# A change to a kernel

A Trainium2 kernel in raw Bass. Each change is traced through the code before it is run; then its result is given, and at the end why.

## The inputs

From the reference program:

~~~python
D_MODEL = 2048
BATCH = 1
SEQ = 128
DEPTH = 1
DEC_BATCH = 1
DEC_SEQ = 512
PAST_LEN = 128
GRID_W = 64
HEAD_DIM = 128
GQA_Q_HEADS = D_MODEL // 256
GQA_KV_HEADS = GQA_Q_HEADS // 4
GQA_GROUP = GQA_Q_HEADS // GQA_KV_HEADS
DIFF_HEADS = D_MODEL // 512
DIFF_V_DIM = 2 * HEAD_DIM
GQA_Q_W = GQA_Q_HEADS * HEAD_DIM
GQA_KV_W = GQA_KV_HEADS * HEAD_DIM
DIFF_QK_W = DIFF_HEADS * 2 * HEAD_DIM
DIFF_V_W = DIFF_HEADS * DIFF_V_DIM
GATE_W = 2 * D_MODEL
PROJ_W = GQA_Q_W + 2 * GQA_KV_W + 2 * DIFF_QK_W + DIFF_V_W + GATE_W
Q_BLOCK = 128
ROPE_THETA = 10000.0
ROPE_PAIRS_PER_AXIS = HEAD_DIM // 4
PEER_HEADS = 8
PEER_N_KEYS = 128
PEER_N_EXPERTS = PEER_N_KEYS * PEER_N_KEYS
PEER_QUERY_DIM = 256
PEER_HALF = PEER_QUERY_DIM // 2
PEER_TOPK = 16
PEER_TOKEN_BLOCK = 128
NORM_EPS = 1e-6
kernel_name = "hybrid_gqa_diffattn_peer_diffusion_step"
~~~

The reference program's inputs, by name, type and shape:

~~~text
x_prompt: float32 [1, 128, 2048]
x_sample: float32 [1, 512, 2048]
c: float32 [1, 2048]
cache_gqa_k: float32 [1, 1, 128, 2, 128]
cache_gqa_v: float32 [1, 1, 128, 2, 128]
cache_diff_k: float32 [1, 1, 128, 4, 2, 128]
cache_diff_v: float32 [1, 1, 128, 4, 256]
c_ctx: float32 [2048]
w_ada: float32 [1, 2048, 12288]
b_ada: float32 [1, 12288]
norm1_g: float32 [1, 2048]
norm2_g: float32 [1, 2048]
w_in: float32 [1, 2048, 8704]
q_norm_g: float32 [1, 128]
k_norm_g: float32 [1, 128]
lambda_q1: float32 [1, 128]
lambda_k1: float32 [1, 128]
lambda_q2: float32 [1, 128]
lambda_k2: float32 [1, 128]
diff_subln_g: float32 [1, 256]
w_branch_a: float32 [1, 1024, 2048]
w_branch_b: float32 [1, 1024, 2048]
w_out: float32 [1, 2048, 2048]
peer_w_query: float32 [1, 2048, 2048]
peer_sub_keys: float32 [1, 8, 2, 128, 128]
peer_u: float32 [1, 16384, 2048]
peer_v: float32 [1, 16384, 2048]
final_norm_g: float32 [2048]
~~~

## The kernel

This version passes the check below. Parts that the changes do not touch are left out, as marked.

~~~python
import math
from contextlib import ExitStack, contextmanager
import numpy as np
import concourse.bass as bass
from concourse import mybir
D = 2048
SEQ = 128
DEC_SEQ = 512
PAST = 128
GRID_W = 64
HD = 128
QH, KVH, DH = 8, 2, 4
VD = 2 * HD
P = 128
KT = D // P
NB = (SEQ + DEC_SEQ) // P
SB = DEC_SEQ // P
CH = 512
# ... lines 19 to 26 left out
ADA_CH, QKV_CH, DCH = 6 * D // CH, ZW // CH, D // CH
GROUP = (1, 1, SB - 1)
ATT_BLOCKS = (1, SB)
WS = 3
HALF = KT // 2 * CH
# ... lines 32 to 37 left out
U_BR = (QKV_CH, U_QKV[1] + SB * QKV_CH, U_QKV[1] + SB * QKV_CH + 6 * DCH)
U_OUT = tuple(u + 4 * DCH * g for u, g in zip(U_BR, GROUP))
U_QRY = tuple(u + DCH * g for u, g in zip(U_OUT, GROUP))
T_O = (NB, NB + 3, NB + 6)
T_M = tuple(t + g for t, g in zip(T_O, GROUP))
T_H = tuple(t + g for t, g in zip(T_M, GROUP))
EPS = 1e-6
# ... lines 45 to 47 left out
PH, NK, TOPK = 8, 128, 16
STEPS = NB * PH
RINGS = (4, 8)
STEP0 = (0, PH, 2 * PH)
class Chain:
    def __init__(self, eng, sem):
        self.eng, self.sem, self.base, self.k = eng, sem, 0, 0
    def link(self, ins):
        ins.then_inc(self.sem, 1)
        self.k += 1
        self.eng.wait_ge(self.sem, self.base + self.k)
# ... lines 59 to 65 left out
        self.base, self.k = start + n * per, 0
def build(nc, I, O):
# ... lines 68 to 70 left out
    mod = nc.dram_tensor("mod_rows", (2, 6 * D), f32).ap()
# ... lines 72 to 77 left out
    xs = I["x_sample"].rearrange("a (b p) d -> (a b) p d", p=P)
    xp = I["x_prompt"].rearrange("a (b p) d -> (a b) p d", p=P)
# ... lines 80 to 99 left out
    with ctx:
# ... lines 101 to 107 left out
        zt_f = sb("zt", [P, NB * CH])
# ... lines 109 to 111 left out
        small = sb("small", [P, 96])
# ... lines 113 to 116 left out
        A1 = SB * D
        G0 = WS * HALF
        W0 = 0
        def ac(lo, n):
            return act[:, lo:lo + n]
        def bg(lo, n):
            return big[:, lo:lo + n]
        def zn(lo, n):
            return zone[:, lo:lo + n]
# ... lines 126 to 131 left out
        w = bg(W0, WS * HALF).rearrange("p (s k n) -> p s k n", s=WS, k=KT // 2)
        zt = zt_f[:, :].rearrange("p (b n) -> p b n", b=NB)
        acc, hcur = bg(G0 + 4 * D, D), bg(G0 + 5 * D, D)
        a0 = tiles(ac(0, SB * D))
        hT = (tiles(bg(G0, D)), a0[:, :, 0:P], a0[:, :, P:SB * P])
        wide = tiles(ac(0, GROUP[2] * D))
        oT = (tiles(ac(A1, D)), tiles(ac(A1, D)), tiles(ac(A1, GROUP[2] * D)))
        mT = (tiles(ac(A1 + D, D)), tiles(ac(A1 + D, D)), wide)
# ... lines 140 to 146 stand in the diff
        onat, tmp4, subg = zn(0, D), zn(D, DH * VD), zn(D + DH * VD, VD)
        QZ, QT = A1, A1 + NB * CH + 2 * CH
        sc2, rep = wk(0, 256), wk(256, 256)
        vals, valsi = wk(512, 32), wk(544, 32).bitcast(u32)
        cand, cand2 = wk(576, 256), wk(832, 256)
        candi, top = wk(1088, 16).bitcast(u32), wk(1104, 16)
        hl = wk(1120, 32).bitcast(u32)
# ... lines 154 to 159 left out
        def slot(g, j):
            return bg((G0 if g < 2 else W0) + (j % RINGS[g // 2]) * D, D)
# ... lines 162 to 165 left out
        mm_done, bank_free = sem("mm_done"), sem("bank_free")
        t_done, t_free = sem("t_done"), sem("t_free")
        cond_in, cond_sig, cond_ready = sem("cond_in"), sem("cond_sig"), sem("cond_ready")
        bada_in, ada_mm, ada_free, ada_out = sem("bada_in"), sem("ada_mm"), sem("ada_free"), [sem(f"ada_out{i}") for i in range(3)]
        nrm = [dict(x=[sem(f"n{s}_x{i}") for i in range(2)], row=sem(f"n{s}_row"), h=sem(f"n{s}_h"))
               for s in range(3)]
        nrm = [dict(nrm[k], base=base, again=again) for k, base, again in ((0, NB, 0), (0, NB + 1, 1), (1, NB + 2, 0), (2, 0, 0))]
        nrm_ms, nrm_rs, h2_out = sem("norm_ms"), sem("norm_rs"), sem("h2_out")
        qk_tab, qn_ms, qn_rs, zo_ready = sem("qk_tab"), sem("qn_ms"), sem("qn_rs"), sem("zo_ready")
        zo_out = [sem(f"zo_out{b}") for b in range(NB)]
# ... lines 176 to 181 left out
        grp = [dict(nat=[sem(f"g{s}_nat{i}") for i in range(2)], gates=sem(f"g{s}_gates_free"), zt=sem(f"g{s}_zt_used"),
                    br=sem(f"g{s}_br_ready"), br_st=[sem(f"g{s}_br_st{i}") for i in range((1, 3)[s])],
                    g1=sem(f"g{s}_g1"), xt=[sem(f"g{s}_xt{i}") for i in range((1, 3)[s])], ou=sem(f"g{s}_ou_ready"),
# ... lines 185 to 199 left out
        QKV_STEPS = {0: 0, 3: 1, 5: 2, 7: 3}
# ... lines 201 to 203 left out
        def _(sp):
            final_row = I["final_norm_g"].rearrange("(a n) -> a n", a=1).to_broadcast([P, D])
            def half(n, i, step, ap):
                sp.wait_ge(w_free, n + 1 + i * step)
                sp.nop(nofuse=True)
                sp.dma_start(w[:, n % WS], ap).then_inc(w_in_sem[n % WS], 16)
            def part(t, h, at):
                return t[:, h * (KT // 2):(h + 1) * (KT // 2), ds(at, CH)]
            with sp.Fori(0, ADA_CH // 3) as i:
                for j in range(6):
                    half(j, i, 6, part(w_ada, j % 2, i * (3 * CH) + (j // 2) * CH))
            half(H_QKV[0], 0, 0, part(w_in, 0, 0))
            half(H_QKV[0] + 1, 0, 0, part(w_in, 1, 0))
# ... lines 217 to 236 stand in the diff
                if p:
# ... lines 238 to 245 stand in the diff
                    if c + 1 < QKV_CH:
                        for j in range(2):
                            half(H_QKV[p] + 2 * (c + 1) + j, 0, 0, part(w_in, j, (c + 1) * CH))
# ... lines 249 to 261 stand in the diff
                for t in range(T):
                    if t >= 2:
                        sp.wait_ge(a["kt"], 3 * (t - 1))
                    at = QB + (t % 2) * NKH * HD
                    blk = t if p else SB
                    cache = t == SB
                    sp.dma_start(bg(at, KVH * HD), ckg if cache else zs[blk, :, KG0:VG0]).then_inc(a["kn"][t % 2], 16)
                    sp.dma_start(bg(at + KVH * HD, 2 * DH * HD), ckd if cache else zs[blk, :, KD0:VD0]).then_inc(a["kn"][t % 2], 16)
                    sp.dma_start(bg(VB + t * VW, KVH * HD), cvg if cache else zs[blk, :, VG0:QD0]).then_inc(a["v"], 16)
                    sp.dma_start(bg(VB + t * VW + KVH * HD, DH * VD), cvd if cache else zs[blk, :, VD0:ZW]).then_inc(a["v"], 16)
                sp.dma_start(subg, I["diff_subln_g"].to_broadcast([P, VD])).then_inc(a["v"], 16)
                if p == 0:
                    for dst, lo, n in ((nkg, KG0, KVH * HD), (nvg, VG0, KVH * HD), (nkd, KD0, 2 * DH * HD), (nvd, VD0, DH * VD)):
                        sp.dma_start(dst, zs[SB, :, lo:lo + n]).then_inc(kv_out, 16)
                sp.wait_ge(a["kt"], 3 * T)
                for b in range(blocks):
# ... lines 278 to 280 left out
                    sp.dma_start(bg(QB, QH * HD), zs[blk, :, QG0:KG0]).then_inc(a["q"], 16)
                    sp.dma_start(bg(QB + QH * HD, QH * HD), zs[blk, :, QD0:KD0]).then_inc(a["q"], 16)
# ... lines 283 to 285 left out
                sp.wait_ge(a["o"], p + blocks)
                sp.dma_start(osd[blk], onat).then_inc(a["st"], 16)
            for g in range(3):
                n, G, s, R = GROUP[g], grp[g], nrm[g], grp[g]["again"]
# ... lines 290 to 295 left out
                if g < 2:
                    sp.wait_ge(att[g]["st"], 16 * (1, NB)[g])
                    sp.dma_start(skn.rearrange("p (c d) -> p c d", c=2 * PH), sub).then_inc(sk_in, 16)
                half(H_BR[g], 0, 0, br(0, 0))
                half(H_BR[g] + 1, 0, 0, br(0, 1))
                for lb in range(n):
# ... lines 302 to 304 left out
                    if lb >= 2:
                        sp.wait_ge(t_done, 4 * (T_O[g] + lb - 1))
                    sp.dma_start(zn((lb % 2) * D, D), osd[block_of(g, lb)]).then_inc(G["nat"][lb % 2], 16)
                if g == 1:
                    sp.dma_start(ac(A1 + D, D), x1d[SB]).then_inc(fa_in, 16)
                    sp.dma_start(ac(A1 + 2 * D, D), mod[1:2, 5 * D:6 * D].to_broadcast([P, D])).then_inc(fa_in, 16)
                    sp.wait_ge(sk_t, 8)
                    sp.dma_start(ac(A1 + 3 * D, D), final_row).then_inc(fa_in, 16)
                def merged_out(c, i):
                    for lb in range(n):
                        sp.wait_ge(G["br"], i * n + (R * DCH + lb + 1))
                        sp.nop(nofuse=True)
                        sp.dma_start(md[block_of(g, lb), :, ds(c * CH, CH)], zn(lb * CH, CH)).then_inc(G["br_st"][lb], 16)
# ... lines 318 to 328 left out
                for lb in range(n):
                    sp.wait_ge(G["br_st"][lb], 16 * DCH * (1 + R))
                if g == 1:
                    sp.wait_ge(y_ready, 1)
                    sp.dma_start(yp[0], ac(A1 + D, D)).then_inc(y_out, 16)
                for lb in range(n):
                    if lb >= 2:
                        sp.wait_ge(t_done, 4 * (T_M[g] + lb - 1))
                    sp.dma_start(zn((lb % 2) * D, D), md[block_of(g, lb)]).then_inc(G["nat"][lb % 2], 16)
                sp.wait_ge(t_done, 4 * (T_M[g] + n))
                cnd = (1, 0, 0)[g]
                sp.dma_start(zn(0, D), mod[cnd:cnd + 1, 2 * D:3 * D].to_broadcast([P, D])).then_inc(G["g1"], 16)
                for c in range(DCH):
                    for lb in range(n):
                        if c:
                            sp.wait_ge(G["ou"], R * DCH + (c - 1) * n + lb + 1)
                        src = (xs[block_of(g, lb)] if g else xp[0])[:, c * CH:(c + 1) * CH]
                        sp.dma_start(zn(D + lb * CH, CH), src).then_inc(G["xt"][lb], 16)
# ... lines 347 to 351 left out
                    for lb in range(n):
                        v = c * n + lb
                        sp.wait_ge(G["ou"], R * DCH + v + 1)
                        sp.dma_start(x1d[block_of(g, lb), :, c * CH:(c + 1) * CH], zt[:, v % 4]).then_inc(G["ou_st"][v % 4], 16)
                for i in range(4):
                    sp.wait_ge(G["ou_st"][i], 16 * (n + R))
                xb, h, A, Bv, gain = nbuf[g]
                sp.dma_start(gain, I["norm2_g"].to_broadcast([P, D])).then_inc(s["row"], 16)
                sp.dma_start(A, mod[cnd:cnd + 1, 4 * D:5 * D].to_broadcast([P, D])).then_inc(s["row"], 16)
                sp.dma_start(Bv, mod[cnd:cnd + 1, 3 * D:4 * D].to_broadcast([P, D])).then_inc(s["row"], 16)
                for lb in range(min(2, n)):
                    sp.dma_start(xb[lb], x1d[block_of(g, lb)]).then_inc(s["x"][lb], 16)
                for lb in range(n):
                    if g == 2:
                        sp.wait_ge(s["h"], lb + 1)
                        sp.dma_start(h2d[lb], h).then_inc(h2_out, 16)
                        if lb + 2 < n:
                            sp.dma_start(xb[lb % 2], x1d[block_of(g, lb + 2)]).then_inc(s["x"][lb % 2], 16)
                for c in range(DCH):
# ... lines 371 to 374 left out
                    for v in range(max(0, c * n - 2), last):
                        sp.wait_ge(G["se"], R * DCH + v + 1)
                        at = (STEP0[g] + PH * (v % n) + 2 * (v // n)) * VD
                        sp.dma_start(scd[:, at:at + CH], zn((v % 4) * CH, CH)).then_inc(G["sc_st"][v % 4], 16)
            sp.wait_ge(t_done, 4 * (T_H[2] + GROUP[2]))
            sp.wait_ge(h2_out, 16 * GROUP[2])
            sp.dma_start(ac(A1, D), x1d[0]).then_inc(fa_in, 16)
            sp.dma_start(ac(A1 + D, D), mod[0:1, 5 * D:6 * D].to_broadcast([P, D])).then_inc(fa_in, 16)
            sp.dma_start(ac(A1 + 2 * D, D), final_row).then_inc(fa_in, 16)
# ... lines 384 to 386 left out
            sp.dma_start(ac(D, D), mod[0:1, 5 * D:6 * D].to_broadcast([P, D])).then_inc(fx_in, 16)
            sp.wait_ge(y_ready, 2)
            sp.dma_start(ys[0], ac(A1, D)).then_inc(y_out, 16)
# ... lines 390 to 399 left out
        def _(pool):
            pool.dma_start(small[:, 0:16], I["c"].rearrange("a (p t) -> (a p) t", p=P)).then_inc(cond_in, 16)
            pool.dma_start(small[:, 16:32], I["c_ctx"].rearrange("(p t) -> p t", p=P)).then_inc(cond_in, 16)
            pool.dma_start(act[0:2, 0:6 * D], I["b_ada"].to_broadcast([2, 6 * D])).then_inc(bada_in, 16)
            for n, v in enumerate(("lambda_q1", "lambda_k1", "lambda_q2", "lambda_k2")):
                pool.dma_start(misc[:, n * HD:(n + 1) * HD], I[v].to_broadcast([P, HD])).then_inc(lam_in, 16)
# ... lines 406 to 414 left out
            with pool.Fori(0, ADA_CH // 3) as i:
                for j in range(3):
                    pool.wait_ge(ada_free, i * 3 + j + 4)
                    pool.nop(nofuse=True)
                    pool.dma_start(mod[:, ds(i * (3 * CH) + j * CH, CH)], zt[0:2, j]).then_inc(ada_out[j], 16)
            def scores_in(step):
                pool.dma_start(sc2, scd[:, ds(step * VD, VD)]).then_inc(sc_in, 16)
            def gathers(g, step, q, at, ahead=True):
                pool.wait_ge(sel_ready, step + 1)
# ... lines 424 to 426 left out
                for j in range(2 * TOPK):
                    pool.wait_ge(ring_free[g // 2], at + j + 1)
                    pool.nop(nofuse=True)
                    pool.indirect_dma_start(
                        slot(g, j), None, eu if j < TOPK else ev,
                        bass.IndirectOffsetOnAxis(ap=sel[:, q, j % TOPK:j % TOPK + 1], axis=0)).then_inc(ring_in[g // 2][j % RINGS[g // 2]], 16)
            for g in range(3):
                for i in range(4):
                    pool.wait_ge(grp[g]["sc_st"][i], 16 * (GROUP[g] + grp[g]["again"]))
# ... lines 436 to 449 left out
        def _(pe):
            def wait_half(n, i, step):
                pe.wait_ge(w_in_sem[n % WS], 16 * (n // WS + 1) + i * (16 * step // WS))
# ... lines 453 to 457 left out
            def chunk(acts, n, i, step, blocks, u, bank_of, depth):
                for h in range(2):
                    wait_half(n + h, i, step)
                    for b in range(blocks):
                        if h == 0:
                            pe.wait_ge(bank_free, u + b + 1 + NB - depth)
# ... lines 464 to 472 left out
            def transposes(B, src):
                for q in range(4):
                    pe.wait_ge(t_free, B * 4 + q + 1)
                    for k in range(4):
                        ins = nc.tensor.transpose(ps[:, (4 + q) * 512 + k * P:(4 + q) * 512 + (k + 1) * P],
                                                  src[:, (4 * q + k) * P:(4 * q + k + 1) * P], ident[:, :])
                    ins.then_inc(t_done, 1)
# ... lines 480 to 482 left out
            cond = small[:, 64:96].rearrange("p (t c) -> p t c", c=2)
            with pe.Fori(0, ADA_CH // 3) as i:
                for j in range(3):
                    pe.wait_ge(ada_free, i * 3 + j + 1)
                    pe.nop(nofuse=True)
                    for h in range(2):
                        wait_half(2 * j + h, i, 6)
                        for k in range(KT // 2):
                            ins = nc.tensor.matmul(ps[0:2, j * 512:(j + 1) * 512], cond[:, h * (KT // 2) + k], w[:, (2 * j + h) % WS, k],
                                                   start=(h + k == 0), stop=(h == 1 and k == KT // 2 - 1))
# ... lines 493 to 512 stand in the diff
                QB, VB = QBS[p], VBS[p]
                kT = ac(KTB, NKH * T * P).rearrange("p (h n) -> p h n", h=NKH)
                qT = misc[:, :].rearrange("p (h n) -> p h n", h=16)
                for t in range(T):
                    pe.wait_ge(a["kn"][t % 2], 32 * (t // 2 + 1))
                    if t:
                        pe.wait_ge(a["ke"], 3 * t)
                    for g, n in enumerate((4, 4, 2)):
                        for j in range(n):
                            at = QB + (t % 2) * NKH * HD + (4 * g + j) * HD
                            ins = nc.tensor.transpose(bank(4 + g, 512)[:, j * P:(j + 1) * P], bg(at, HD), ident[:, :])
# ... lines 524 to 526 left out
                with pe.Fori(0, blocks) as i:
# ... lines 528 to 571 left out
            for g in range(3):
                n, G, R = GROUP[g], grp[g], grp[g]["again"]
                if g < 2:
                    qkv(g)
                    attention(g)
                    pe.wait_ge(att[g]["oe"], 12 * (1, NB)[g] + 2)
# ... lines 578 to 585 left out
                for lb in range(n):
                    pe.wait_ge(G["nat"][lb % 2], 16 * (2 * R + lb // 2 + 1))
                    transposes(T_O[g] + lb, zn((lb % 2) * D, D))
                pe.wait_ge(t_free, (T_O[g] + n) * 4 + 4)
                with pe.Fori(0, DCH) as c:
# ... lines 591 to 593 left out
                    for p_ in range(2):
                        nh = H_BR[g] + 4 + p_
                        wait_half(nh, c, 6)
                        for b in range(n):
                            v = (2 + p_) * n + b
                            pe.wait_ge(bank_free, u + (v + 2))
                            products(oT[g][:, p_ * (KT // 2):(p_ + 1) * (KT // 2)], b, nh, bk(v), True, True).then_inc(mm_done, 1)
                        release(u + (3 + p_) * n)
                for lb in range(n):
                    first = (n + 1 - lb % 2) // 2
                    pe.wait_ge(G["nat"][lb % 2], 16 * (2 * R + first + lb // 2 + 1))
                    transposes(T_M[g] + lb, zn((lb % 2) * D, D))
                pe.wait_ge(t_free, (T_M[g] + n) * 4 + 4)
                for c in range(DCH):
                    chunk(mT[g], H_OUT[g] + 2 * c, 0, 0, n, U_OUT[g] + c * n, lambda b: bk(c * n + b), 4)
                for lb in range(n):
                    pe.wait_ge(nrm[g]["h"], R + lb + 1)
                    transposes(T_H[g] + lb, nbuf[g][1])
                pe.wait_ge(t_free, (T_H[g] + n) * 4 + 4)
                units = DCH * n
                def turn(v):
                    pe.wait_ge(bank_free, U_QRY[g] + v + NB + 1)
                    if v:
                        pe.wait_ge(G["te"], R * DCH + v)
# ... lines 618 to 620 left out
                def keys(v):
                    pe.wait_ge(G["te"], R * DCH + v + 1)
                    if v:
                        pe.wait_ge(G["se"], R * DCH + v)
# ... lines 625 to 628 left out
                for c in range(DCH):
                    nh = H_QRY[g] + 2 * c
                    for h in range(2):
                        wait_half(nh + h, 0, 0)
                        for b in range(n):
                            v = c * n + b
                            if h == 0:
                                pe.wait_ge(bank_free, U_QRY[g] + v + 2)
# ... lines 637 to 650 left out
        def _(sa):
            def evac(u, bk, to, func=ACT.Copy):
                sa.wait_ge(mm_done, u + 1)
                nc.scalar.activation(to, bank(bk), func).then_inc(bank_free, 1)
            def transposed(B, b, dst):
                for q in range(4):
                    sa.wait_ge(t_done, B * 4 + q + 1)
                    nc.scalar.activation(dst[:, 4 * q:4 * q + 4, b * P:(b + 1) * P],
                                         bank(4 + q).rearrange("p (k n) -> p k n", k=4), ACT.Copy).then_inc(t_free, 1)
            def root(s, b):
                sa.wait_ge(nrm_ms, s["base"] + b + 1)
                nc.scalar.activation(small[:, 1:2], small[:, 0:1], ACT.Sqrt).then_inc(nrm_rs, 1)
            def top_exps(step):
                sa.wait_ge(tk_neg, step + 1)
                nc.scalar.activation(ex16, top, ACT.Exp, bias=ntop, accum_out=exsum).then_inc(tk_exp, 1)
            def gelus(g, at):
                sa.wait_ge(ring_free[g // 2], at + RINGS[g // 2] + TOPK)
                nc.scalar.activation(gel, dots, ACT.Gelu).then_inc(ge_done, 1)
            def final_root(nth):
                sa.wait_ge(f_ms, nth)
                nc.scalar.activation(small[:, 1:2], small[:, 0:1], ACT.Sqrt).then_inc(f_rs, 1)
            sa.sem_inc(bank_free, NB)
            sa.sem_inc(t_free, 4)
            sa.sem_inc(att[0]["ex"], 2)
            sa.wait_ge(cond_in, 32)
# ... lines 676 to 684 stand in the diff
                    for lb in range(n):
                        x = c * n + lb
                        sa.wait_ge(zo_ready, Z0[p] + x + (1 if p else SB))
                        evac(U_QKV[p] + x, x % 4, zt[:, lb])
# ... lines 689 to 694 stand in the diff
            def attention(p):
                a = att[p]
                T, blocks = (SB + 1, SB) if p else (1, 1)
                kT = ac(KTB, NKH * T * P).rearrange("p (h n) -> p h n", h=NKH)
                for t in range(T):
                    for g, n in enumerate((4, 4, 2)):
                        sa.wait_ge(a["kt"], 3 * t + g + 1)
                        nc.scalar.activation(kT[:, 4 * g:4 * g + n, t * P:(t + 1) * P],
                                             bank(4 + g, n * P).rearrange("p (h n) -> p h n", h=n), ACT.Copy).then_inc(a["ke"], 1)
                for i in range(blocks):
                    qb = i + p
                    def exps(sc):
# ... lines 707 to 714 left out
                        nc.scalar.activation(zt_f[:, sl * 640:sl * 640 + T * P], ps[:, lo:lo + T * P], ACT.Exp,
                                             bias=small[:, 16 + sl:17 + sl], scale=SCALE,
                                             accum_out=small[:, 20 + sl:21 + sl]).then_inc(a["ex"], 1)
# ... lines 718 to 735 left out
                    nc.scalar.activation(small[:, 12:16], small[:, 8:12], ACT.Sqrt).then_inc(a["rs"], 1)
            for g in range(3):
                n, G, R = GROUP[g], grp[g], grp[g]["again"]
# ... lines 739 to 748 left out
                with sa.Fori(0, DCH) as c:
                    u = c * (4 * n) + U_BR[g]
                    for p_ in range(2):
                        for lb in range(n):
                            if p_ == 0:
                                sa.wait_ge(G["gates"], c * n + (R * DCH + lb + 1))
                            v = p_ * n + lb
                            evac(u + v, v % 4, zn((p_ * SB + lb) * CH, CH), ACT.Sigmoid)
                        if g == 2 and p_ == 0:
                            top_exps(c + (PH + 1))
                            gelus(1, c * (2 * TOPK) + PH * 2 * TOPK)
                    for p_ in range(2):
                        for lb in range(n):
                            v = (2 + p_) * n + lb
                            sa.wait_ge(G["zt"], c * (2 * n) + (2 * DCH * R + p_ * n + lb + 1))
                            evac(u + v, v % 4, zt[:, (p_ * n + lb) % ZTS[g]])
                if g == 1:
                    sa.wait_ge(y_out, 16)
                for lb in range(n):
                    transposed(T_M[g] + lb, lb, mT[g])
                for c in range(DCH):
                    for lb in range(n):
                        v = c * n + lb
                        if v == 0:
                            sa.wait_ge(G["zt"], 2 * DCH * (n + R) + ZTS[g])
# ... lines 774 to 786 stand in the diff
                        if v >= 4:
                            sa.wait_ge(G["tq"], v - 3)
                        evac(U_QRY[g] + v, v % 4, zt[:, v % 4])
                    if 1 <= v <= units:
                        sa.wait_ge(G["tq"], R * DCH + v)
                        if v >= 2:
                            sa.wait_ge(G["sk"], R * DCH + v - 1)
                        nc.scalar.activation(qts[:, :], bank(5), ACT.Copy).then_inc(G["te"], 1)
                    if v >= 2:
                        x = v - 2
                        sa.wait_ge(G["sk"], R * DCH + x + 1)
# ... lines 798 to 808 stand in the diff
            final_root(2)
            with sa.Fori(0, GROUP[2]) as b:
                with sa.Fori(0, PH) as h:
                    m = b * PH + h
                    top_exps(m + 2 * PH + 1)
                    gelus(2, m * (2 * TOPK))
                final_root(b + 3)
        @block.vector
        def _(dve):
# ... lines 818 to 820 left out
            def signal(ins, s, value):
                ins.then_inc(s, 1)
                dve.wait_ge(s, value)
# ... lines 824 to 830 left out
            for n in range(2):
                link(V.tensor_tensor_reduce(out=misc[:, 512:512 + HD], in0=misc[:, 2 * n * HD:(2 * n + 1) * HD],
                                            in1=misc[:, (2 * n + 1) * HD:(2 * n + 2) * HD], scale=1.0, scalar=0.0,
                                            op0=ALU.mult, op1=ALU.add, accum_out=small[:, 4 + n:5 + n]))
            dve.sem_inc(lam_dot, 1)
            dve.wait_ge(lam_exp, 1)
            link(V.tensor_tensor(small[:, 6:7], small[:, 5:6], small[:, 4:5], ALU.subtract))
            link(V.tensor_scalar(small[:, 6:7], small[:, 6:7], -LAM_INIT, None, ALU.add))
            dve.wait_ge(bada_in, 16)
            with dve.Fori(0, ADA_CH // 3) as i:
                for j in range(3):
                    dve.wait_ge(ada_mm, i * 3 + j + 1)
                    dve.nop(nofuse=True)
                    V.tensor_tensor(zt[0:2, j], ps[0:2, j * 512:(j + 1) * 512], act[0:2, ds(i * (3 * CH) + j * CH, CH)],
                                    ALU.add).then_inc(ada_free, 1)
# ... lines 846 to 872 stand in the diff
            qgain, kgain = ac(QT + 2 * SB * HD, HD), ac(QT + 2 * SB * HD + HD, HD)
            def hview(ap, h):
                return ap.rearrange("p (h d) -> p h d", h=h)
            def halves(ap, h):
                return ap.rearrange("p (h a e d) -> p h a e d", h=h, a=2, e=2)
            def head_norm(u, b, nh, g):
                z = zt[:, b, 0:nh * HD]
                link(V.tensor_tensor(t1[:, 0:nh * HD], z, z, ALU.mult))
                link(V.tensor_reduce(small[:, 28:28 + nh], hview(t1[:, 0:nh * HD], nh), AX.X, ALU.add))
                signal(V.tensor_scalar(small[:, 8:8 + 4], small[:, 28:32], 1.0 / HD, EPS, ALU.mult, ALU.add), qn_ms, u + 1)
                dve.wait_ge(qn_rs, u + 1)
                link(V.reciprocal(small[:, 24:28], small[:, 12:16]))
                link(V.tensor_tensor(hview(z, nh), hview(z, nh), small[:, 24:24 + nh].unsqueeze(2).to_broadcast([P, nh, HD]), ALU.mult))
                link(V.tensor_tensor(hview(z, nh), hview(z, nh), g.unsqueeze(1).to_broadcast([P, nh, HD]), ALU.mult))
            def finish(x, b, rot):
                if rot:
# ... lines 889 to 897 left out
                    ins = V.tensor_tensor(zo(b)[:, 0:n], t1[:, 0:n], t2[:, 0:n], ALU.add)
# ... lines 899 to 915 left out
            def choose(step, q):
                dve.wait_ge(sc_in, step * 16 + 16)
# ... lines 918 to 922 left out
                V.tensor_scalar(ntop, top[:, 0:1], -1.0, None, ALU.mult).then_inc(tk_neg, 1)
# ... lines 924 to 934 left out
                dve.wait_ge(tk_exp, step + 1)
# ... lines 936 to 939 left out
            def peer_step(g, step, q, m, ahead=True, during=None):
                ring, R = g // 2, RINGS[g // 2]
                for k in range(TOPK):
                    dve.wait_ge(ring_in[ring][k % R], m * (32 // R * 16) + (k // R + 1) * 16)
                    t = slot(g, k)
                    V.tensor_tensor_reduce(out=t, in0=t, in1=hcur, scale=1.0, scalar=0.0, op0=ALU.mult, op1=ALU.add,
                                           accum_out=dots[:, k:k + 1]).then_inc(ring_free[ring], 1)
                    if during:
                        during(k)
                if ahead:
                    choose(step + 1, 1 - q)
                dve.wait_ge(ge_done, step + 1)
                link(V.tensor_tensor(coef, gel, wts[:, q * 16:q * 16 + 16], ALU.mult))
                for k in range(TOPK):
                    dve.wait_ge(ring_in[ring][k % R], m * (32 // R * 16) + ((TOPK + k) // R + 1) * 16)
                    signal(V.scalar_tensor_tensor(acc, slot(g, k), coef[:, k:k + 1], acc, ALU.mult, ALU.add),
                           ring_free[ring], m * 32 + R + TOPK + k + 1)
                    if during:
                        during(TOPK + k)
            def final(x1, gate, gain, nth):
                link(V.tensor_tensor(acc, acc, gate, ALU.mult))
                link(V.tensor_tensor(acc, acc, x1, ALU.add))
                link(V.tensor_tensor_reduce(out=x1, in0=acc, in1=acc, scale=1.0, scalar=0.0, op0=ALU.mult, op1=ALU.add,
                                            accum_out=small[:, 2:3]))
                signal(V.tensor_scalar(small[:, 0:1], small[:, 2:3], 1.0 / D, EPS, ALU.mult, ALU.add), f_ms, nth)
                dve.wait_ge(f_rs, nth)
                link(V.reciprocal(small[:, 3:4], small[:, 1:2]))
                link(V.scalar_tensor_tensor(x1, acc, small[:, 3:4], gain, ALU.mult, ALU.mult))
                dve.sem_inc(y_ready, 1)
            def qkv(p):
                n = ATT_BLOCKS[p]
                def unit(x):
                    c, lb = x // n, x % n
                    dve.wait_ge(bank_free, U_QKV[p] + x + NB + 1)
                    if c < NORMED:
                        head_norm(NORMED * p + x, lb, 4 if c < 2 else 2, qgain if c < 2 else kgain)
                    if c:
# ... lines 977 to 983 stand in the diff
                    if p and c in QKV_STEPS:
                        step = QKV_STEPS[c]
                        peer_step(0, step, step % 2, step, during=lambda k: unit(c * n + k // 4) if k % 4 == 3 else None)
                        c += 2
# ... lines 988 to 993 stand in the diff
                T, blocks = (SB + 1, SB) if p else (1, 1)
                def weights(sc):
                    return zt_f[:, (sc % 4) * 640:(sc % 4) * 640 + T * P]
                for b in range(blocks):
                    qb = b + p
                    def maxes(sc):
                        dve.wait_ge(a["sc"], qb * 16 + sc + 1)
                        lo = (sc % 2) * 1024
                        link(V.tensor_reduce(small[:, 32 + sc % 4:33 + sc % 4], ps[:, lo:lo + T * P], AX.X, ALU.max))
                        signal(V.tensor_scalar(small[:, 16 + sc % 4:17 + sc % 4], small[:, 32 + sc % 4:33 + sc % 4], -SCALE, None, ALU.mult),
                               a["nm"], qb * 16 + sc + 1)
                    def normed(sc):
                        inv = small[:, 36 + sc % 4:37 + sc % 4]
                        dve.wait_ge(a["ex"], qb * 16 + sc + 3)
                        link(V.reciprocal(inv, small[:, 20 + sc % 4:21 + sc % 4]))
                        if sc < 8:
                            V.tensor_scalar(weights(sc), weights(sc), inv, None, ALU.mult).then_inc(a["pn"], 1)
                        elif sc % 2 == 0:
                            link(V.tensor_scalar(weights(sc), weights(sc), inv, None, ALU.mult))
                        else:
                            link(V.tensor_scalar(inv, inv, small[:, 6:7], None, ALU.mult))
                            V.scalar_tensor_tensor(weights(sc), weights(sc), inv, weights(sc - 1), ALU.mult, ALU.add).then_inc(a["pn"], 1)
# ... lines 1016 to 1052 left out
            for g in range(3):
                n, G, R = GROUP[g], grp[g], grp[g]["again"]
# ... lines 1055 to 1057 left out
                if g == 1:
                    dve.wait_ge(fa_in, 48)
                    final(ac(A1 + D, D), ac(A1 + 2 * D, D), ac(A1 + 3 * D, D), 1)
                def merge(c):
                    u = c * (4 * n) + U_BR[g]
                    for lb in range(n):
                        dve.wait_ge(bank_free, u + (2 * n + lb + NB + 1))
                        link(V.tensor_tensor(zn(lb * CH, CH), zn(lb * CH, CH), zt[:, lb % ZTS[g]], ALU.mult))
                        dve.sem_inc(G["zt"], 1)
                    for lb in range(n):
                        gb = zn((SB + lb) * CH, CH)
                        dve.wait_ge(bank_free, u + (3 * n + lb + NB + 1))
                        link(V.tensor_tensor(gb, gb, zt[:, (n + lb) % ZTS[g]], ALU.mult))
                        dve.sem_inc(G["zt"], 1)
# ... lines 1072 to 1084 stand in the diff
                else:
                    with ch.loop(DCH // 2, 2 * (STEP + 2 * n)) as i:
                        for j in range(2):
# ... lines 1088 to 1106 stand in the diff
            dve.wait_ge(fa_in, 96)
            final(ac(A1, D), ac(A1 + D, D), ac(A1 + 2 * D, D), 2)
            start = ch.base + ch.k
            per_block = PH * STEP + 2 + 5
            with dve.Fori(0, GROUP[2]) as b:
                ch.base, ch.k = b * per_block + start, 0
                dve.wait_ge(hn_in, b * 16 + 16)
                link(V.tensor_copy(hcur, ac(2 * D, D)))
                dve.sem_inc(h_taken, 1)
                link(V.memset(acc, 0.0))
                dve.nop(nofuse=True)
                with dve.Fori(0, PH // 2) as hp:
                    for q in range(2):
                        ch.base, ch.k = b * per_block + start + 2 + hp * (2 * STEP) + q * STEP, 0
                        m = b * PH + hp * 2 + q
# ... lines 1122 to 1132 left out
def rope_tables():
    f = np.float32
    rows = DEC_SEQ // GRID_W
    row = np.repeat(np.arange(rows, dtype=f), GRID_W)
# ... lines 1137 to 1139 left out
    ar, ac = row[:, None] * inv, col[:, None] * inv
# ... lines 1141 to 1143 left out
def kernel(**inputs):
# ... lines 1145 to 1147 left out
    arrays, I = {}, {}
    cos, sin = rope_tables()
    for name, a in [(n, np.ascontiguousarray(inputs[n])) for n in _INS] + [("rope_cos", cos), ("rope_sin", sin)]:
        arrays[f"in_{name}"] = a
        I[name] = nc.dram_tensor(f"in_{name}", a.shape, mybir.dt.from_np(a.dtype), kind="ExternalInput").ap()
# ... lines 1153 to 1156 left out
~~~

## The check

Each version is built for the chip and then run in the instruction-level simulator with its race detector on. The run must end, and the outputs must be finite and agree with the reference within bounds. A version can fail by a data race, a semaphore race, a deadlock, NaN or inf, wrong values, a read of memory that it has not written, or a refusal by the build. The simulator fills memory that was never written with NaN and refuses most reads of bytes that still belong to an earlier tile.

## Change 1, to the kernel above

~~~diff
--- before.py
+++ after.py
@@ -140,7 +140,8 @@
         h2T = (tiles(ac(A1 + 2 * D, D)), tiles(ac(A1 + 2 * D, D)), wide)
         narrow = ((ac(A1 + 3 * D, D),), hcur, zn(0, D), zn(D, D), acc)
         nbuf = (narrow, narrow,
-                ((ac(A1, D), ac(A1 + D, D)), ac(A1 + 2 * D, D), ac(A1 + 3 * D, D), zn(0, D), zn(D, D)))
+                ((ac(A1, D), ac(A1 + D, D)), ac(A1 + 2 * D, D), ac(A1 + 3 * D, D), zn(0, D), zn(D, D)),
+                ((bg(G0 + D, D), bg(G0 + 2 * D, D)), bg(G0 + 3 * D, D), acc, hcur, zn(0, D)))
         KTB, PTB = A1, A1 + 6400
         QBS, VBS = (G0 + 4 * D + 256, W0 + (SB + 1) * VW), (G0 + D, W0)
         skn = ac(A1 + 3 * D, D)
@@ -217,20 +218,16 @@
             for j in range(3):
                 sp.wait_ge(ada_out[j], 16 * (ADA_CH // 3))
             s = nrm[3]
-            xb, h, A, Bv, gain = nbuf[2]
+            xb, h, A, Bv, gain = nbuf[3]
+            def norm1_x(b):
+                sp.dma_start(xb[b % 2], xs[b - 1] if b else xp[0]).then_inc(s["x"][b % 2], 16)
             sp.dma_start(gain, I["norm1_g"].to_broadcast([P, D])).then_inc(s["row"], 16)
-            for b in range(NB):
-                c = 0 if b < SB else 1
-                if b in (0, SB):
-                    if b:
-                        sp.wait_ge(s["h"], b)
-                    sp.dma_start(A, mod[c:c + 1, D:2 * D].to_broadcast([P, D])).then_inc(s["row"], 16)
-                    sp.dma_start(Bv, mod[c:c + 1, 0:D].to_broadcast([P, D])).then_inc(s["row"], 16)
-                if b >= 2:
-                    sp.wait_ge(s["h"], b - 1)
-                sp.dma_start(xb[b % 2], xs[b] if b < SB else xp[0]).then_inc(s["x"][b % 2], 16)
-            sp.wait_ge(s["h"], NB)
-            sp.wait_ge(t_done, NB * 4)
+            for c in (1, 0):
+                if c == 0:
+                    sp.wait_ge(s["h"], 1)
+                sp.dma_start(A, mod[c:c + 1, D:2 * D].to_broadcast([P, D])).then_inc(s["row"], 16)
+                sp.dma_start(Bv, mod[c:c + 1, 0:D].to_broadcast([P, D])).then_inc(s["row"], 16)
+                norm1_x(1 - c)
             def qkv_blocks(p):
                 return range(SB) if p else (SB,)
             def qkv(p):
@@ -238,8 +235,9 @@
                     half(H_QKV[1], 0, 0, part(w_in, 0, 0))
                     half(H_QKV[1] + 1, 0, 0, part(w_in, 1, 0))
                     sp.wait_ge(mm_done, U_QRY[0] + DCH)
-                    sp.dma_start(ac(QT, SB * HD).rearrange("p (b d) -> p b d", b=SB), I["rope_cos"].rearrange("(b p) d -> p b d", p=P)).then_inc(qk_tab, 16)
-                    sp.dma_start(ac(QT + SB * HD, SB * HD).rearrange("p (b d) -> p b d", b=SB), I["rope_sin"].rearrange("(b p) d -> p b d", p=P)).then_inc(qk_tab, 16)
+                    for b in range(SB):
+                        sp.dma_start(ac(QT + b * HD, HD), I["rope_cos"][b * P:(b + 1) * P, :]).then_inc(qk_tab, 16)
+                        sp.dma_start(ac(QT + (SB + b) * HD, HD), I["rope_sin"][b * P:(b + 1) * P, :]).then_inc(qk_tab, 16)
                 sp.dma_start(ac(QT + 2 * SB * HD, HD), I["q_norm_g"].to_broadcast([P, HD])).then_inc(qk_tab, 16)
                 sp.dma_start(ac(QT + 2 * SB * HD + HD, HD), I["k_norm_g"].to_broadcast([P, HD])).then_inc(qk_tab, 16)
                 for c in range(QKV_CH):
@@ -249,13 +247,18 @@
                     for lb, b in enumerate(qkv_blocks(p)):
                         sp.wait_ge(zo_ready, Z0[p] + c * ATT_BLOCKS[p] + lb + SB + 1)
                         sp.dma_start(zs[b, :, c * CH:(c + 1) * CH], ac(QZ + lb * CH, CH)).then_inc(zo_out[b], 16)
+                    if p == 0 and c % 2 == 0 and c // 2 + 2 < NB:
+                        sp.wait_ge(nrm[3]["h"], c // 2 + 1)
+                        norm1_x(c // 2 + 2)
                 for b in qkv_blocks(p):
                     sp.wait_ge(zo_out[b], 16 * QKV_CH)
             def attention(p):
                 a = att[p]
                 T, blocks = (SB + 1, SB) if p else (1, 1)
                 QB, VB = QBS[p], VBS[p]
-                if p:
+                if p == 0:
+                    sp.wait_ge(nrm[3]["h"], NB)
+                else:
                     sp.wait_ge(w_free, H_BR[1] + 3)
                     for i in range(4):
                         sp.wait_ge(grp[0]["sc_st"][i], 16)
@@ -493,20 +496,24 @@
                         ins.then_inc(ada_mm if h else w_free, 1)
                     pe.wait_ge(ada_mm, i * 3 + j + 1)
                     pe.sem_inc(w_free, 1)
+            def norm1_turn(b):
+                pe.wait_ge(nrm[3]["h"], b + 1)
+                transposes(b, nbuf[3][1])
             pe.wait_ge(const_ready, 2)
-            for b in range(NB):
-                pe.wait_ge(nrm[3]["h"], b + 1)
-                transposes(b, nbuf[2][1])
-            pe.wait_ge(t_free, NB * 4 + 4)
+            norm1_turn(0)
+            pe.wait_ge(t_free, 4 + 4)
             pe.wait_ge(ada_free, 3 + ADA_CH)
             def qkv(p):
                 if p:
+                    pe.wait_ge(t_free, NB * 4 + 4)
                     with pe.Fori(0, QKV_CH // 3) as i:
                         for j in range(3):
                             chunk(a0, H_QKV[1] + 2 * j, i, 6, SB, i * (3 * SB) + (U_QKV[1] + j * SB), lambda b: b, 4)
                 else:
                     for c in range(QKV_CH):
                         chunk(hT[0], H_QKV[0] + 2 * c, 0, 0, 1, U_QKV[0] + c, lambda b: c % 4, 4)
+                        if c % 2:
+                            norm1_turn(c // 2 + 1)
             def attention(p):
                 a = att[p]
                 T, blocks = (SB + 1, SB) if p else (1, 1)
@@ -676,9 +683,8 @@
             nc.scalar.activation(small[:, 32:64], small[:, 0:32], ACT.Sigmoid).then_inc(cond_sig, 1)
             sa.wait_ge(lam_dot, 1)
             nc.scalar.activation(small[:, 4:6], small[:, 4:6], ACT.Exp).then_inc(lam_exp, 1)
-            for b in range(NB):
-                root(nrm[3], b)
-                transposed(b, b % SB, a0 if b < SB else hT[0])
+            root(nrm[3], 0)
+            transposed(0, 0, hT[0])
             def qkv(p):
                 n = ATT_BLOCKS[p]
                 for c in range(QKV_CH):
@@ -689,6 +695,11 @@
                         if c < NORMED:
                             sa.wait_ge(qn_ms, NORMED * p + x + 1)
                             nc.scalar.activation(small[:, 12:16], small[:, 8:12], ACT.Sqrt).then_inc(qn_rs, 1)
+                    if p == 0 and c < 2 * SB:
+                        if c % 2 == 0:
+                            root(nrm[3], c // 2 + 1)
+                        else:
+                            transposed(c // 2 + 1, c // 2, a0)
                     if p and c in QKV_STEPS:
                         top_exps(QKV_STEPS[c] + 1)
                         gelus(0, QKV_STEPS[c] * 2 * TOPK)
@@ -774,13 +785,16 @@
                         if v >= 4:
                             sa.wait_ge(G["ou_st"][v % 4], 16 * (v // 4))
                         evac(U_OUT[g] + v, v % 4, zt[:, v % 4])
-                    if g == 2 and c in (0, 2):
-                        step = PH + 4 + c // 2
-                        top_exps(step + 1)
-                        gelus(1, step * 2 * TOPK)
+                        if g == 2 and v in (2, 8):
+                            step = PH + 4 + v // 6
+                            top_exps(step + 1)
+                            gelus(1, step * 2 * TOPK)
                 for lb in range(n):
                     root(nrm[g], lb)
                     transposed(T_H[g] + lb, lb, h2T[g])
+                if g == 2:
+                    top_exps(PH + 7)
+                    gelus(1, (PH + 6) * 2 * TOPK)
                 units = DCH * n
                 for v in range(units + 2):
                     if v < units:
@@ -798,11 +812,8 @@
                         if x >= 4:
                             sa.wait_ge(G["sc_st"][x % 4], 16 * (x // 4))
                         nc.scalar.activation(zn((x % 4) * CH, CH), bank(6), ACT.Copy).then_inc(G["se"], 1)
-                    if g == 2 and v in (3, 9):
-                        step = PH + (6 if v == 3 else 7)
-                        if v == 3:
-                            top_exps(step + 1)
-                        gelus(1, step * 2 * TOPK)
+                    if g == 2 and v == 9:
+                        gelus(1, (PH + 7) * 2 * TOPK)
                 if g < 2:
                     top_exps(STEP0[g])
             top_exps(2 * PH)
@@ -846,27 +857,25 @@
                 for j in range(3):
                     dve.wait_ge(ada_out[j], i * 16 + 16)
             dve.wait_ge(ada_free, 3 + ADA_CH)
-            def norm(s, g, blocks, T0):
+            def norm(s, g, b, T0):
                 xb, h, A, Bv, gain = nbuf[g]
-                R = s["again"]
-                for b in range(blocks):
-                    x = xb[b % 2]
-                    if b in (0, SB):
-                        dve.wait_ge(s["row"], 48 * (1 + R) if b == 0 else 80)
-                        link(V.scalar_tensor_tensor(A, A, 1.0, gain, ALU.add, ALU.mult))
-                    dve.wait_ge(s["x"][b % 2], 16 * (b // 2 + 1 + R))
-                    if b:
-                        dve.wait_ge(t_done, 4 * (T0 + b))
-                        if s is nrm[2]:
-                            dve.wait_ge(h2_out, 16 * b)
-                    link(V.tensor_tensor_reduce(out=h, in0=x, in1=x, scale=1.0, scalar=0.0, op0=ALU.mult, op1=ALU.add,
-                                                accum_out=small[:, 2:3]))
-                    signal(V.tensor_scalar(small[:, 0:1], small[:, 2:3], 1.0 / D, EPS, ALU.mult, ALU.add), nrm_ms, s["base"] + b + 1)
-                    dve.wait_ge(nrm_rs, s["base"] + b + 1)
-                    link(V.reciprocal(small[:, 3:4], small[:, 1:2]))
-                    link(V.scalar_tensor_tensor(h, x, small[:, 3:4], A, ALU.mult, ALU.mult))
-                    signal(V.tensor_tensor(h, h, Bv, ALU.add), s["h"], R + b + 1)
-            norm(nrm[3], 2, NB, 0)
+                R, x = s["again"], xb[b % 2]
+                if b == 0 or (b == 1 and g == 3):
+                    dve.wait_ge(s["row"], 48 * (1 + R) if b == 0 else 80)
+                    link(V.scalar_tensor_tensor(A, A, 1.0, gain, ALU.add, ALU.mult))
+                dve.wait_ge(s["x"][b % 2], 16 * (b // 2 + 1 + R))
+                if b:
+                    dve.wait_ge(t_done, 4 * (T0 + b))
+                    if g == 2:
+                        dve.wait_ge(h2_out, 16 * b)
+                link(V.tensor_tensor_reduce(out=h, in0=x, in1=x, scale=1.0, scalar=0.0, op0=ALU.mult, op1=ALU.add,
+                                            accum_out=small[:, 2:3]))
+                signal(V.tensor_scalar(small[:, 0:1], small[:, 2:3], 1.0 / D, EPS, ALU.mult, ALU.add), nrm_ms, s["base"] + b + 1)
+                dve.wait_ge(nrm_rs, s["base"] + b + 1)
+                link(V.reciprocal(small[:, 3:4], small[:, 1:2]))
+                link(V.scalar_tensor_tensor(h, x, small[:, 3:4], A, ALU.mult, ALU.mult))
+                signal(V.tensor_tensor(h, h, Bv, ALU.add), s["h"], R + b + 1)
+            norm(nrm[3], 3, 0, 0)
             def zo(b):
                 return ac(QZ + b * CH, CH)
             t1, t2 = ac(QZ + NB * CH, CH), ac(QZ + (NB + 1) * CH, CH)
@@ -977,7 +986,7 @@
                         dve.wait_ge(zo_out[lb if p else SB], 16 * c)
                     heads = (4, 4, 2, 4, 4, 4, 4, 0, 0)[c]
                     finish(Z0[p] + x, lb, heads if p else 0)
-                dve.wait_ge(qk_tab, 96 if p else 32)
+                dve.wait_ge(qk_tab, 32 + (32 + 32 * SB if p else 0))
                 link(V.memset(small[:, 28:32], 0.0))
                 c = 0
                 while c < QKV_CH:
@@ -988,6 +997,8 @@
                     else:
                         for lb in range(n):
                             unit(c * n + lb)
+                        if p == 0 and c % 2 == 0 and c < 2 * SB:
+                            norm(nrm[3], 3, c // 2 + 1, 0)
                         c += 1
             def attention(p):
                 a = att[p]
@@ -1072,13 +1083,12 @@
                         signal(V.tensor_tensor(zn(lb * CH, CH), zn(lb * CH, CH), gb, ALU.add), G["br"], c * n + (R * DCH + lb + 1))
                     stored(G["br_st"], c * 16 + (16 * DCH * R + 16))
                     dve.sem_inc(G["gates"], n)
-                def residual(c):
-                    for lb in range(n):
-                        v = c * n + lb
-                        dve.wait_ge(bank_free, U_OUT[g] + v + NB + 1)
-                        link(V.tensor_tensor(zt[:, v % 4], zt[:, v % 4], zn(c * CH, CH), ALU.mult))
-                        dve.wait_ge(G["xt"][lb], 16 * (R * DCH + c + 1))
-                        signal(V.tensor_tensor(zt[:, v % 4], zt[:, v % 4], zn(D + lb * CH, CH), ALU.add), G["ou"], R * DCH + v + 1)
+                def residual(v):
+                    c, lb = v // n, v % n
+                    dve.wait_ge(bank_free, U_OUT[g] + v + NB + 1)
+                    link(V.tensor_tensor(zt[:, v % 4], zt[:, v % 4], zn(c * CH, CH), ALU.mult))
+                    dve.wait_ge(G["xt"][lb], 16 * (R * DCH + c + 1))
+                    signal(V.tensor_tensor(zt[:, v % 4], zt[:, v % 4], zn(D + lb * CH, CH), ALU.add), G["ou"], R * DCH + v + 1)
                 if g < 2:
                     with ch.loop(DCH, 2 * n) as c:
                         merge(c)
@@ -1088,19 +1098,21 @@
                             peer_step(1, i * 2 + (PH + j), j, i * 2 + (PH + j))
                             merge(i * 2 + j)
                 dve.wait_ge(G["g1"], 16 * (1 + R))
-                for c in range(DCH):
-                    residual(c)
-                    if g == 2 and c in (0, 2):
-                        peer_step(1, PH + 4 + c // 2, c // 2, PH + 4 + c // 2)
-                norm(nrm[g], g, n, T_H[g])
                 if g < 2:
+                    for v in range(DCH * n):
+                        residual(v)
+                    norm(nrm[g], g, 0, T_H[g])
                     link(V.memset(acc, 0.0))
                     choose(STEP0[g], 0)
                     if g == 0:
                         dve.sem_inc(ring_free[0], RINGS[0])
                 else:
+                    half_ = DCH * n // 2
                     for j in range(2):
-                        peer_step(1, PH + 6 + j, j, PH + 6 + j, ahead=j == 0)
+                        peer_step(1, PH + 4 + j, j, PH + 4 + j,
+                                  during=lambda k: residual(j * half_ + k // 5 - 1) if k and k % 5 == 0 else None)
+                    peer_step(1, PH + 6, 0, PH + 6, during=lambda k: norm(nrm[2], 2, (k - 1) // 4, T_H[2]) if k in (1, 5, 9) else None)
+                    peer_step(1, PH + 7, 1, PH + 7, ahead=False)
             choose(2 * PH, 0)
             dve.wait_ge(grp[2]["sk"], DCH * GROUP[2])
             dve.sem_inc(ring_free[1], RINGS[1])
~~~

### Trace

1. Hunks in order.
- `nbuf` gains entry 3: x at `bg(G0+D)` and `bg(G0+2D)`, h at `bg(G0+3D)`, A in `acc`, Bv in `hcur`, gain in `zn(0,D)`.
- SP: the norm1 loads become `norm1_x(b)`. Two are issued up front and three inside `qkv(0)`; the waits `s["h"] >= NB` and `t_done >= NB*4` go.
- SP: the rope tables load in 8 DMAs. `attention(0)` gains a wait `h >= NB`.
- PE: `norm1_turn(0)` first, turns 1..4 at odd c. The `t_free` wait 24 moves to p=1.
- ACT: root and transposed are spread over c. The top-exp point for step 15 and the gelu point for step 14 move.
- DVE: `norm` takes one b, the `qk_tab` target changes, `residual` takes v, and `during` hooks are added in group 2.

2. Memory of `nbuf[3]`. `hT[0]` is `bg(G0, D)` and `w` ends at G0, so neither overlaps. `attention(0)` loads K at G0+4D+256 (over A and Bv) and V at G0+D (over x). Both follow the new `sp.wait_ge(nrm[3]["h"], NB)`, and h=5 means every norm read has ended. V covers 1280 elements and never reaches h at G0+3D. This closes.

3. `act` against `b_ada` (0..12287, rows 0 and 1). QT = 8192+2560+1024 = 11776, so the gains land at 12800..13055, and SP has waited for all `ada_out`. This closes as well.

4. Banks 4..7. In `attention(0)` PE writes banks 4 to 6 with no `t_free` wait. Could ACT still be reading them for `transposed(4)` at c=7? The K loads follow `zo_out >= 144`, which needs DVE's unit 8, which needs ACT's evac 8, issued after `transposed(4)`. The Trainium skill's page on PSUM says the ScalarE queue is strict FIFO, so this ordering is carried indirectly by ACT's own order.

5. `qk_tab`: 32 for p=0, then 8*16 + 32 = 160 more, total 192. The new target is 32 + 32 + 128 = 192. The slices are [128,128] into 128 columns. The counts agree.

6. Norm1 counts as intended, on `nrm[3]` (semaphores `n2_*`). Block 0: row 48, x[0] 16. Block 1, after unit 0: row 80, x[1] 16, t_done 4. Block 2, after unit 2: x[0] must reach 16*(2//2+1) = 32, t_done 8. Block 3: x[1] 32. Block 4: x[0] 48, t_done 16. PE turns at c = 1, 3, 5, 7 need h = 2, 3, 4, 5, and ACT alternates root and transposed to match. The schedule holds if the x increments arrive on `n2_x0` and `n2_x1`.

7. Do they? The helper is
`def norm1_x(b): sp.dma_start(xb[b % 2], ...).then_inc(s["x"][b % 2], 16)`.
It names `xb` and `s` from the enclosing `_(sp)` and takes neither as an argument, so Python looks them up when it is called. The calls for b=0 and b=1 sit right after `s = nrm[3]`, so they increment `n2_x0` and `n2_x1` to 16 each.

8. The calls for b = 2, 3, 4 are in `qkv(0)`. SP's driving loop begins `for g in range(3):` and `n, G, s, R = GROUP[g], grp[g], nrm[g], grp[g]["again"]`. Is `qkv(0)` called before or after that rebinding? The end of `attention` (`sp.dma_start(osd[blk], onat)`) stands directly before `for g`, and nothing is left out between them. The left-out lines 290 to 295 follow the rebinding, and the call can only be there, since the next printed line already waits for `att[g]["st"]`. So at the call `s` is `nrm[0]`.

9. `xb` is rebound only at `xb, h, A, Bv, gain = nbuf[g]`, later in the g=0 iteration, so in `qkv(0)` the destination is still `nbuf[3]`'s. The data therefore goes to the right buffer, but the increment goes to `nrm[0]["x"][0]`, which is `n0_x0`. `nrm[0]` is built from k=0 and `nrm[3]` from k=2, so they are different semaphores. The waits beside it spell `nrm[3]["h"]` and are unaffected.

10. Follow it. At c=0 SP waits h >= 1, loads x(2) and raises `n0_x0` to 16; `n2_x0` stays at 16. DVE does unit 0, norm of block 1 (`n2_x1` = 16, met), unit 1, unit 2, then norm of block 2: `dve.wait_ge(s["x"][0], 32)` with its own s = `nrm[3]`. Nothing else raises `n2_x0`, so DVE stops there.

11. Who stops with it: ACT at `root(nrm[3], 2)` for `nrm_ms` 3, PE at `norm1_turn(2)` for h = 3, SP soon after, since unit 3 never finishes and `zo_ready` does not advance. Does an earlier fault come first? x(2) overwrites xb[0] after h >= 1, x(3) overwrites xb[1] after h >= 2, and the wait on `n0_x0` belongs to group 0's norm2, which is not reached. No earlier fault appears.

12. Remaining places, group 2. `during` with k = 5, 10, ..., 30 gives residual 0..5 and 6..11. ACT has evac 2 (or 8) before the top-exp that DVE needs after its third residual. Norm at k = 1, 5, 9 gives b = 0, 1, 2, and ACT does the three roots before `top_exps(15)` and gelu 14. Gelu 15 stays at v == 9. The waits nest without a cycle.

13. Weighing. Buffers, `qk_tab` and group 2's interleaving hold; the bank reuse rests on ACT's FIFO. The increment under the rebound `s` is met on every schedule, at the third norm1 block, before any output. The forecast is a hang, with DVE waiting for 32 on a semaphore that stays at 16.

Verdict before the run: it deadlocks (chance of passing: 4 in 100).

### Result

The version deadlocked.

~~~text
DeadlockException: Deadlock detected!
simulate(): machine quiescent with 6 timeline(s) still parked — deadlock:
  The program has branches, so an instruction said to be still to come may never run.
  Core 0: DVE is stuck at I-7640 (EventSemaphore, just before kernel.py:871): n2_x0 (Sem129) is 16 and must be >= 32. Everything found on this core that adds to it has run; SP I-127 (DMACopy, kernel.py:223) is the last in program order.
  Core 0: PL is stuck at I-1121 (EventSemaphore, just before kernel.py:424): g0_sc_st0 (Sem193) is 0 and must be >= 16. SP I-392 (DMACopy, kernel.py:381) would add 16, but comes 130 instructions after I-169, where SP is stuck; 1 more instruction would add to it.
  Core 0: ACT is stuck at I-6188 (Activation, kernel.py:669): norm_ms (Sem133) is 2 and must be >= 3. DVE I-7643 (TensorScalarPtr, kernel.py:873) would add 1, but comes 3 instructions after I-7640, where DVE is stuck; 7 more instructions would add to it.
  Core 0: PE is stuck at I-3441 (EventSemaphore, just before kernel.py:480): n2_h (Sem132) is 2 and must be >= 3. DVE I-7650 (TensorTensor, kernel.py:877) would add 1, but comes 7 instructions after I-7640, where DVE is stuck; 2 more instructions would add to it.
  Core 0: SP is stuck at I-169 (DMACopy, kernel.py:249): zo_ready (Sem139) is 7 and must be >= 8. DVE I-7654 (TensorCopy, kernel.py:909) would add 1, but comes 9 instructions after I-7640, where DVE is stuck; 41 more instructions would add to it.
~~~

## Trying a fix

Steps 7 to 10 already found this: `norm1_x` looks up `s` when called, so block 2's 16 goes to `n0_x0`; `n2_x0` stays at 16 while DVE needs 32. The repair names entry 3's semaphores and buffers inside the helper.

~~~diff
--- before.py
+++ after.py
@@ -221,5 +221,5 @@
             xb, h, A, Bv, gain = nbuf[3]
             def norm1_x(b):
-                sp.dma_start(xb[b % 2], xs[b - 1] if b else xp[0]).then_inc(s["x"][b % 2], 16)
+                sp.dma_start(nbuf[3][0][b % 2], xs[b - 1] if b else xp[0]).then_inc(nrm[3]["x"][b % 2], 16)
             sp.dma_start(gain, I["norm1_g"].to_broadcast([P, D])).then_inc(s["row"], 16)
             for c in (1, 0):
~~~

All five calls now name `nrm[3]` and `nbuf[3]`, so `n2_x0` reaches 48 and `n2_x1` 32, exactly what blocks 4 and 3 wait for, and group 0's `n0_x0` receives no stray counts. The patch adds no instruction. What remains is anything the early stop hid: bank reuse entering `attention(0)`, the rope loads, and the nested steps of group 2. Recounting their waits shows no cycle, though left-out lines leave some doubt. Chance of passing: 83 in 100.

The patched version passed the check.

The pass confirms that the patch cures the fault in the simulator; it says nothing certain of a chip, on which the patched version was not run. The two norm1 x loads up front and the three inside `qkv(0)` keep their places and no wait is added, so nothing of the change is given up. The run took the patch whole, so it does not prove `nbuf[3][0]` needed. The printed code shows no other place to mend.

## Why change 1 failed

The rule that decides the case is Python's: a nested function reads an enclosing variable when it is called. It comes from the language, applied to the printed code.

Before the change the x loads stood inline, directly after `s = nrm[3]` and ahead of `for g in range(3):`, so no rebinding could come between.

A chip would hang too: no instruction supplies the missing 16, and the Trainium skill's page on debugging hangs lists unsatisfiable semaphore waits as a usual cause.

The trace in hindsight. The forecast before the first run was right. Steps 8 and 9 decided it, by separating the rebound `s` from the still valid `xb`. Step 8 places the `qkv(0)` call in left-out lines by inference; the message supports it, since no later load adds to `n2_x0`.

Step 2 has one false statement: "K at G0+4D+256 (over A and Bv)". At p = 0 K covers 10*128 = 1280 elements, up to G0+4D+1536, and Bv starts at G0+5D = G0+4D+2048. K touches only A. The Q loads, 2048 elements from the same start, reach Bv.

The patched version keeps the buffers, the `qk_tab` total of 192, the bank reuse and group 2's interleaving, so its pass settles those doubts for the simulator.

To carry over. When a change moves inline code into a nested helper that is also called later, check each enclosing name it uses for a rebinding between definition and call, and count the increments each semaphore then receives.
